# A change to a kernel

A Trainium2 kernel in raw Bass. Each change is traced through the code before it is run; then its result is given, and at the end why.

## The inputs

From the reference program:

~~~python
D_MODEL = 1024
BATCH = 1
SEQ = 2048
DEPTH = 1
DEC_BATCH = 8
DEC_SEQ = 8
PAST_LEN = 1024
PAGE_SIZE = 128
D_MIX = D_MODEL
H_M = 5
HD_M = 128
D_M = H_M * HD_M
H_A = 6
HD_A = 64
D_A = H_A * HD_A
CONV_W = 4
MLSTM_CHUNK = 64
DILATED_PATTERNS = ((128, 1), (512, 4), (2048, 16))
MAX_WINDOW = 2048
D_FF = ((8 * D_MODEL + 767) // 768) * 256
N_IN = 4 * D_M + 2 * H_M + 3 * D_A
EPS = 1e-6
kernel_name = "hymba_mlstm_dilated_swa_decoder_step"
_drawn_inputs = setup_inputs
def setup_inputs(seed: int = 0) -> dict:
    key = jax.random.key(seed)
    ks = jax.random.split(key, 24)
    f32 = jnp.float32
    wb = min(MAX_WINDOW, PAST_LEN)
    def nrm(k, shape, s=1.0):
        return s * jax.random.normal(k, shape, f32)
    return {
        "x_prompt": nrm(ks[0], (BATCH, SEQ, D_MODEL)),
        "x_sample": nrm(ks[1], (DEC_BATCH, DEC_SEQ, D_MODEL)),
        "cache_kv": nrm(ks[2], (DEPTH, DEC_BATCH, wb, 2, H_A, HD_A)),
        "state_C": nrm(ks[3], (DEPTH, DEC_BATCH, H_M, HD_M, HD_M), 0.05),
        "state_n": nrm(ks[4], (DEPTH, DEC_BATCH, H_M, HD_M), 0.1),
        "state_m": nrm(ks[5], (DEPTH, DEC_BATCH, H_M), 0.5),
        "state_conv": nrm(ks[6], (DEPTH, DEC_BATCH, CONV_W - 1, 2 * D_M)),
        "g_mix_pre": 1.0 + nrm(ks[7], (DEPTH, D_MODEL), 0.02),
        "g_mix_post": 1.0 + nrm(ks[8], (DEPTH, D_MODEL), 0.02),
        "g_ffn_pre": 1.0 + nrm(ks[9], (DEPTH, D_MODEL), 0.02),
        "g_ffn_post": 1.0 + nrm(ks[10], (DEPTH, D_MODEL), 0.02),
        "w_in": nrm(ks[11], (DEPTH, D_MODEL, N_IN), D_MODEL ** -0.5),
        "b_gates": jnp.concatenate(
            [nrm(ks[12], (DEPTH, H_M), 0.1),
             jnp.linspace(3.0, 6.0, H_M, dtype=f32)[None] + nrm(ks[13], (DEPTH, H_M), 0.1)], axis=-1),
        "w_conv": nrm(ks[14], (DEPTH, CONV_W, 2 * D_M), CONV_W ** -0.5),
        "g_mh": 1.0 + nrm(ks[15], (DEPTH, D_M), 0.02),
        "w_out": nrm(ks[16], (DEPTH, D_MIX, D_MODEL), D_MIX ** -0.5),
        "w_gate": nrm(ks[17], (DEPTH, D_MODEL, D_FF), D_MODEL ** -0.5),
        "w_up": nrm(ks[18], (DEPTH, D_MODEL, D_FF), D_MODEL ** -0.5),
        "w_down": nrm(ks[19], (DEPTH, D_FF, D_MODEL), D_FF ** -0.5),
    }
def setup_inputs(seed=0):
    import zlib
    import numpy as np
    out = dict(_drawn_inputs(seed))
    spreads = {}
    factors = {'g_mix_post': 3.604, 'g_ffn_pre': 3.429, 'g_ffn_post': 5.047, 'g_mh': 3.737}
    for name, (base, spread) in spreads.items():
        noise = np.random.default_rng([zlib.crc32(name.encode()), seed]).standard_normal(out[name].shape)
        drawn = base * np.exp(spread * noise) if base else spread * noise
        out[name] = __import__('jax').numpy.asarray(drawn.astype(out[name].dtype))
    for name, factor in factors.items():
        out[name] = (out[name] * factor).astype(out[name].dtype)
    return out
~~~

## The kernel

This version passes the check below. Parts that the changes do not touch are left out, as marked.

~~~python
from contextlib import ExitStack
import concourse.bass as bass
from concourse import mybir
F32 = mybir.dt.float32
BF16 = mybir.dt.bfloat16
ALU = mybir.AluOpType
ACT = mybir.ActivationFunctionType
ds = bass.ds
P = 128
D_MODEL = 1024
SEQ = 2048
DEC_BATCH = 8
DEC_SEQ = 8
PAST_LEN = 1024
H_M, HD_M = 5, 128
H_A, HD_A = 6, 64
D_M = H_M * HD_M
D_A = H_A * HD_A
CONV_W = 4
HIST = CONV_W - 1
# ... lines 21 to 24 left out
TILES = SEQ // P
SAMPLE_TILE = TILES
KT = D_MODEL // P
CHUNK = 512
CHUNKS = [(c * CHUNK, CHUNK) for c in range(SEQ // CHUNK)] + [(SEQ, NSAMP)]
NC = len(CHUNKS)
# ... lines 31 to 34 left out
PAIRS = H_A // 2
# ... lines 36 to 43 left out
CACHE_TILES = FAR_TILES + NEAR_TILES
KEYS = CACHE_TILES * P + DEC_SEQ
HT = H_A * DEC_SEQ
# ... lines 47 to 57 left out
class Sems:
    def __init__(self, nc):
        self._nc, self._taken = nc, []
    def new(self, *names):
        made = [self._nc.alloc_semaphore(name=n) for n in names]
        self._taken += made
        return made
# ... lines 65 to 79 left out
def product(pe, out, w_hi, w_lo, x_hi, x_lo, first, last, in_parts=False):
# ... lines 81 to 83 left out
DILATIONS = (1, 4, 16)
# ... lines 85 to 88 left out
VROW = 2 * 2 * (HD_A + 1)
def pattern_units():
    units = []
    for pair in range(PAIRS):
        for pat, dil in enumerate(DILATIONS):
# ... lines 94 to 102 left out
CLASSES = DILATIONS[2]
RUN = (P // CLASSES, P * DILATIONS[1] // CLASSES, P)
# ... lines 105 to 109 left out
def key_order(pat):
    run = RUN[pat]
    return [(n % run) * (P // run) + n // run for n in range(P)]
def query_tile(tokens, pat, r, b):
    dil = DILATIONS[pat]
    return tokens.rearrange("p (i r) -> p r i", r=dil)[:, r, b * P:(b + 1) * P]
def cached_rows(queue, g, tile, loaded, b, first):
    cols = slice(first, first + D_A)
    far = g.cache_kv[ds(b, 1), 0:FAR, cols].rearrange("o (f n r) c -> (o f) n r c", f=FAR_TILES, r=FAR_STRIDE)
    for f in range(FAR_TILES):
        queue.dma_start(tile[:, f, :], far[f, :, 0:DEC_SEQ, :]).then_inc(loaded, 16)
    near = g.cache_kv[ds(b, 1), FAR:, cols].rearrange("o (t p) c -> p (o t) c", p=P)
    queue.dma_start(tile[:, FAR_TILES:CACHE_TILES, :], near).then_inc(loaded, 16)
def stage_inputs_and_prompt_attention(nc, g, sems):
# ... lines 124 to 127 left out
    n_units = len(units)
    per_pair = n_units // PAIRS
    n_q, n_rows = NC, TILES + 1
    sequence_end = [max(u for u in range(n_units) if units[u][0:2] == (pair, pat)) + 1
# ... lines 132 to 138 stand in the diff
    stores_before = lambda slot, step: (step - slot + STAGES - 1) // STAGES
    with ExitStack() as ctx:
        sb = lambda n, s, d=F32, to=ctx: to.enter_context(nc.sbuf_tensor(n, s, d))
        pb = lambda n, w=CHUNK, to=ctx: to.enter_context(nc.psum_tensor(n, [P, w], F32))
        keys = g.a_keys[:, :].bitcast(BF16).rearrange("p (i q a n) -> p i q a n", i=2, q=PAIRS, a=2)
        k_hi, k_lo = keys[:, 0, :, :, :], keys[:, 1, :, :, :]
        raw_gates, raw_q, raw_kv = [g.a_w_raw[:, :, c0:c1] for c0, c1 in
                                    ((0, N_GATES), (N_GATES, N_GATES + D_A), (N_GATES + D_A, N_GATES + 3 * D_A))]
        q_area = [sb(f"a_x_then_q_st{i}", [P, NTOK]) for i in range(2)]
        q_st = [area[:, :].bitcast(BF16).rearrange("p (a n) -> p a n", a=2) for area in q_area]
        x = [q_area[i // 2][:, i % 2 * D_MODEL:(i % 2 + 1) * D_MODEL] for i in range(X_SLOTS)]
        gate_rows = [area[:, 2 * D_MODEL:] for area in q_area]
        xn_area = sb("a_xn_then_q_cls", [P, SEQ])
# ... lines 152 to 159 left out
        ps_q = [turned_then_q[:, i * CHUNK:(i + 1) * CHUNK] for i in range(2)]
        with ExitStack() as rows_scope:
# ... lines 162 to 164 left out
            kv = [sb(f"a_kv{i}", [P, 2 * D_A], to=rows_scope) for i in range(2)]
            vb = [g.a_vb[:, i * PAIRS * VROW:(i + 1) * PAIRS * VROW].rearrange("p (q i a c) -> p q i a c", q=PAIRS, i=2, a=2)
                  for i in range(2)]
            ps_k = [pb(f"a_ps_k{i}", to=rows_scope) for i in range(2)]
            ps_v = [pb(f"a_ps_v{i}", to=rows_scope) for i in range(2)]
            ps_kt = pb("a_ps_kt", 2 * CHUNK, rows_scope)
        v = [sb(f"a_v{i}", [P, TILES, VROW], BF16) for i in range(2)]
# ... lines 172 to 180 left out
        x_in = sems.new(*(f"a_x_in{i}" for i in range(X_SLOTS)))
        (gain_in, ident_in, gate_bias_in, pads_zeroed, power_ready, ss_ready, ms_ready, rstd_ready, xn_ready, turned_ready, hi_ready,
         turned_free, q_hi_split, q_split, gate_copied, gate_kept) = sems.new(
            "a_gain_in", "a_ident_in", "a_gate_bias_in", "a_pads_zeroed", "a_power_ready", "a_ss_ready", "a_ms_ready", "a_rstd_ready",
            "a_xn_ready", "a_turned_ready", "a_hi_ready", "a_turned_free", "a_q_hi_split", "a_q_split", "a_gate_copied", "a_gate_kept")
# ... lines 186 to 192 stand in the diff
         kv_done, k_turned, k_high, k_done, s_ready, s_done, exp_done, p_turned, p_high, p_done, pv_done, o_kept, q_sorted, low_kept) = sems.new(
# ... lines 194 to 219 stand in the diff
        with nc.Block() as block:
            @block.sync
            def _(sp):
                def load_x(t):
                    if t >= X_SLOTS:
                        sp.wait_ge(xn_ready, t - X_SLOTS + 1)
                    src = g.x_prompt[t * P:(t + 1) * P, :] if t < TILES else g.x_sample
                    sp.dma_start(x[t % X_SLOTS][0:rows_of(t), :], src).then_inc(x_in[t % X_SLOTS], 16)
# ... lines 228 to 244 left out
                for t in range(n_rows):
                    s, n = t % 2, rows_of(t)
                    if t + 6 < n_rows:
                        load_x(t + 6)
                    sp.wait_ge(rows_act, t + 1)
                    sp.wait_ge(kv_done, t + 1)
                    dst = g.kv_prompt[t * P:(t + 1) * P, :] if t < TILES else g.kv_sample
# ... lines 252 to 274 stand in the diff
                    sp.wait_ge(o_kept, 2 * step + 2)
                    sp.wait_ge(low_kept, 2 * step + 2)
                    rows = g.comb_dram[pat, :, pair * 2 * ROW:(pair + 1) * 2 * ROW]
                    rows = rows.rearrange("(b i r) c -> i b r c", i=P, r=dil)
                    dst = rows[:, 0, r0:r0 + n, :] if pat == 2 else rows[:, b0:b0 + n, r0, :]
                    src = stage[step % STAGES][:, 0:n, :, :].rearrange("p j a c -> p j (a c)")
                    sp.dma_start(dst, src).then_inc(store[step % STAGES], 16)
                    k = sequence_of(2 * step)
                    if k == len(sequence_end) - 1 and 2 * step == sequence_end[k - 1]:
                        sp.wait_ge(q_ready, PAIRS * n_q)
# ... lines 285 to 295 stand in the diff
            def _(pool):
                def sort_queries(pair, part):
                    if part == 0:
                        pool.wait_ge(q_done, (pair + 1) * n_q)
                        if pair:
                            pool.wait_ge(s_ready, pair * per_pair)
                    a, here = part // 4, slice(part % 4 * CLASSES // 4, (part % 4 + 1) * CLASSES // 4)
                    nc.gpsimd.tensor_copy(q_cls[:, a, :].rearrange("p (r i) -> p r i", r=CLASSES)[:, here, :],
                                          in_classes(q_st[pair % 2][:, a, 0:SEQ])[:, here, :]).then_inc(q_sorted, 1)
                def keep_low(u):
                    pair, pat, a, q_tiles = units[u]
                    step, n = u // 2, len(q_tiles)
                    if u % 2 == 0 and step >= STAGES:
                        pool.wait_ge(store[step % STAGES], step // STAGES * 16)
                    pool.wait_ge(s_done, u + 1)
                    nc.gpsimd.tensor_copy(stage[step % STAGES][:, 0:n, a, HD_A + 1], low[:, u % LOWS, 0:n]).then_inc(low_kept, 1)
# ... lines 312 to 324 left out
                    inverse_rms(t)
                for u in range(n_units):
                    keep_low(u)
# ... lines 328 to 339 stand in the diff
                    n = rows_of(t)
                    pe.wait_ge(xn_ready, t + 1)
                    if t:
# ... lines 343 to 346 left out
                def rows(t, ks=range(KT)):
# ... lines 348 to 353 left out
                    toks = slice(t * P, t * P + n)
                    for k in ks:
                        if t < 2:
                            pe.wait_ge(w_split, k + 1)
                        for out, cols in ((ps_k[s], slice(0, D_A)), (ps_v[s], slice(D_A, 2 * D_A + N_GATES))):
                            mm = product(nc.tensor, out[0:n, 0:cols.stop - cols.start], g.act_hi[:, k, toks], g.act_lo[:, k, toks],
# ... lines 360 to 377 left out
                def queries(pair, i, ks):
# ... lines 379 to 381 left out
                    if 0 in ks and nth >= 2:
                        pe.wait_ge(q_done, nth - 1)
                    cols = slice(pair * P, (pair + 1) * P)
# ... lines 385 to 389 left out
                def scores(u):
                    pair, pat, a, q_tiles = units[u]
                    if u % per_pair == 0:
                        pe.wait_ge(q_done, (pair + 1) * n_q if pair else 1)
                    if u == AHEAD:
                        pe.wait_ge(q_done, n_q)
# ... lines 396 to 400 left out
                    for r, b in q_tiles:
                        n = len(key_blocks(pat, r, b))
                        q = (q_cls[:, a, r * P:(r + 1) * P] if pat == 2 else
                             query_tile(q_st[pair % 2][:, a, 0:SEQ], pat, r, b))
                        for k, first in ((k_hi, True), (k_lo, False)):
                            mm = nc.tensor.matmul(ps_s[u % 2][:, at:at + n * P], q, key_run(k[:, pair, a, :], pat, r, b + 1 - n, n),
                                                  start=first, stop=not first)
                        at += n * P
                    mm.then_inc(s_ready, 1)
                def turn_probs(u):
                    pair, pat, a, q_tiles = units[u]
                    n = sum(len(key_blocks(pat, r, b)) for r, b in q_tiles)
# ... lines 413 to 418 left out
                    mm.then_inc(p_turned, 1)
                def weigh_values(u):
                    pair, pat, a, q_tiles = units[u]
# ... lines 422 to 429 stand in the diff
                    at = 0
                    for j, (r, b) in enumerate(q_tiles):
                        out = ps_o[u % 2][:, j * (HD_A + 1):(j + 1) * (HD_A + 1)]
                        blocks = key_blocks(pat, r, b)
                        for i, (kr, kb) in enumerate(blocks):
                            tile = v[k % 2][:, kb * DILATIONS[pat] + kr, :].rearrange("p (i a c) -> p i a c", i=2, a=2)
                            here = slice(at, at + P)
                            mm = product(nc.tensor, out, pt_hi[u % PT][:, here], pt_lo[u % PT][:, here], tile[:, 0, a, :],
                                         tile[:, 1, a, :], i == 0, i == len(blocks) - 1)
                            at += P
                    mm.then_inc(pv_done, 1)
# ... lines 441 to 477 left out
            def _(act):
# ... lines 479 to 502 left out
                def keep_rows(t):
# ... lines 504 to 510 left out
                    if t < TILES:
                        twice = ps_k[s][:, 0:D_A].rearrange("p (h d) -> p h d", h=H_A).unsqueeze(2).to_broadcast([P, H_A, 2, HD_A])
                        nc.scalar.activation(k_twice[s][:, :].rearrange("p (h i d) -> p h i d", h=H_A, i=2), twice,
                                             ACT.Copy).then_inc(rows_act, 1)
                    else:
                        nc.scalar.activation(kv[s][0:n, 0:D_A], ps_k[s][0:n, 0:D_A], ACT.Copy).then_inc(rows_act, 1)
                def keep_keys(t):
                    if t == 0:
# ... lines 519 to 534 stand in the diff
                    at = 0
                    for j, (r, b) in enumerate(q_tiles):
                        n = len(key_blocks(pat, r, b)) * P
                        here = probs[u % PROBS][:, at:at + n]
                        last = nc.scalar.activation(here, here, ACT.Exp, bias=low[:, u % LOWS, j:j + 1], scale=-1.0)
                        at += n
                    last.then_inc(exp_done, 1)
                def keep_probs(u):
                    pair, pat, a, q_tiles = units[u]
                    n = sum(len(key_blocks(pat, r, b)) for r, b in q_tiles) * P
                    act.wait_ge(p_turned, u + 1)
                    if u >= PT:
                        act.wait_ge(pv_done, u - PT + 1)
                    nc.scalar.activation(pt_hi[u % PT][:, 0:n], ps_t[u % 2][:, 0:n], ACT.Copy).then_inc(p_high, 1)
                def keep_output(u):
                    pair, pat, a, q_tiles = units[u]
                    n = len(q_tiles)
                    act.wait_ge(pv_done, u + 1)
# ... lines 553 to 557 left out
                def soften(part, step):
                    cols = SOFT_PARTS[part]
                    soft, f_rows = g.gates[SOFT_ROW:, cols], g.gates[F_GATE_ROW:GATE_ROWS, cols]
                    if step:
                        act.wait_ge(g.soft_done, part * 3 + step)
                    else:
                        act.wait_ge(gate_kept, -(-cols.stop // P))
# ... lines 565 to 598 left out
                keep_queries(0, 0)
                keep_gates(TILES)
                soften(1, 0)
                keep_queries(0, 1)
                soften(1, 1)
                keep_queries(0, 2)
# ... lines 605 to 607 left out
                for i in range(3, n_q):
                    keep_queries(0, i)
                keep_probs(0)
                for u in range(n_units):
                    if u + 2 < n_units:
                        exponentials(u + 2)
# ... lines 614 to 621 stand in the diff
                    nc.vector.memset(vb[s][:, :, 0, :, HD_A:], 1.0).then_inc(zeroed, 1)
                    nc.vector.memset(vb[s][:, :, 1, :, HD_A:], 0.0).then_inc(zeroed, 1)
                dve.wait_ge(zeroed, 4)
                def scale(t):
# ... lines 626 to 629 left out
                def keep_lower(t):
                    cols = slice(t * P, t * P + rows_of(t))
                    dve.wait_ge(hi_ready, t + 1)
                    nc.vector.tensor_tensor(g.act_lo[:, :, cols], turned[:, :, 0:rows_of(t)], g.act_hi[:, :, cols],
# ... lines 634 to 639 left out
                def split_q(half):
                    ks = slice(half * KT // 2, (half + 1) * KT // 2)
# ... lines 642 to 644 left out
                def keep_rows(t):
# ... lines 646 to 658 left out
                        return
                    nc.vector.tensor_copy(kv[s][0:n, D_A:], ps_v[s][0:n, 0:D_A]).then_inc(rows_dve, 1)
                    dve.wait_ge(rows_act, t + 1)
                    once = k_twice[s][:, :].rearrange("p (h i d) -> p h i d", h=H_A, i=2)[:, :, 0, :]
# ... lines 663 to 669 stand in the diff
                    nc.vector.tensor_tensor(vb[s][:, :, 1, :, 0:HD_A], rows, vb[s][:, :, 0, :, 0:HD_A], ALU.subtract).then_inc(v_done, 1)
                def keep_keys(t):
                    if t == TILES:
                        dve.wait_ge(k_turned, t + 1)
                        nc.vector.tensor_copy(g.k_new[:, :], ps_kt[:, 0:PAIRS * NSAMP]).then_inc(k_done, 1)
# ... lines 675 to 695 stand in the diff
                    if u == 0 or sequence_of(u - 1) != k:
                        dve.wait_ge(bias_in[k % 2], (k // 2 + 1) * 16)
                    if u >= LOWS:
                        dve.wait_ge(low_kept, u - LOWS + 1)
# ... lines 700 to 703 left out
                    for j, (r, b) in enumerate(q_tiles):
                        n = len(key_blocks(pat, r, b)) * P
                        off = BAND[pat] - n
                        last = nc.vector.tensor_tensor_reduce(
# ... lines 708 to 710 left out
                    last.then_inc(s_done, 1)
                def keep_probs(u):
                    pair, pat, a, q_tiles = units[u]
                    n = sum(len(key_blocks(pat, r, b)) for r, b in q_tiles) * P
                    dve.wait_ge(p_high, u + 1)
                    if u >= PT:
                        dve.wait_ge(pv_done, u - PT + 1)
# ... lines 718 to 727 left out
                for k in range(3, KT):
                    split(k)
                    if k == 6:
                        scale(2)
# ... lines 732 to 734 left out
                scale(3)
                keep_rows(0)
                for t in range(1, n_rows):
# ... lines 738 to 741 left out
                    if t + 3 < n_rows:
                        scale(t + 3)
                    if t + 3 == n_rows:
                        nc.vector.memset(g.q_pairs[:, :], 0.0)
                keep_keys(n_rows - 1)
                for i in range(3):
# ... lines 748 to 754 stand in the diff
                    keep_queries(0, i)
                mask_scores(2)
                keep_probs(0)
                for u in range(n_units):
                    if u + AHEAD < n_units:
# ... lines 760 to 767 stand in the diff
TAB_GAIN = TAB_CONV + 2 * CONV_W
TAB_HIST = TAB_GAIN + 1
TAB_N = TAB_HIST + 2 * DEC_BATCH * HIST
TAB = TAB_N + DEC_BATCH
K_SCALE = HD_M ** -0.5
ROW_W, ROW_E, ROW_M = 32, 64, 96
def stage_sample_and_gates(nc, g, sems):
    NEW = CACHE_TILES * P
    BIG = CHUNK // P
    with ExitStack() as ctx:
# ... lines 778 to 812 left out
        (k_in1, v_in0, v_in1, k_turned, big_hi, small_hi, big_done, small_done, q_high, ready, s_ready, s_done, exp_done,
         rden_done, p_done, p_turned, p_kept, o_ready, o_kept, o_turned, o_hi, o_lo) = sems.new(
# ... lines 815 to 817 left out
        (tab_in, carries_in, zeroed, gates_turned, tables_done, f_copied, lf_done, m_done, b_done, ends_done, decay_log,
         decay_exp, rows_exp, log_u_done, u_done, log_w_done, log_e_done, own_done, decay_ready, tok_ready, tok_done, out_dma) = sems.new(
# ... lines 820 to 822 left out
        k_in, v_in = [g.s_k_in0, k_in1], [v_in0, v_in1]
# ... lines 824 to 826 left out
        TOK_BANKS = [ps_big[0], ps_big[1], ps_small[1], ps_big[0], ps_big[1]]
# ... lines 828 to 832 left out
        with nc.Block() as block:
            @block.sync
            def _(sp):
                def keys(b):
                    cached_rows(sp, g, k_raw[b % 2], k_in[b % 2], b, 0)
                def values(b):
                    cached_rows(sp, g, v[b % 2], v_in[b % 2], b, D_A)
                    sp.dma_start(v[b % 2][0:DEC_SEQ, CACHE_TILES, :], g.kv_sample[ds(b * DEC_SEQ, DEC_SEQ), D_A:])\
                        .then_inc(v_in[b % 2], 16)
# ... lines 842 to 879 left out
            def _(pe):
# ... lines 881 to 909 left out
                def turn_k(b, slot, nth, pair):
# ... lines 911 to 915 left out
                    for tile in range(CACHE_TILES):
                        to = ps_big[bank] if tile < BIG else ps_small[bank]
# ... lines 918 to 941 left out
                def attend(b, slot, nth, more):
# ... lines 943 to 960 left out
                    for pair in range(PAIRS):
                        cols = slice(pair * P, (pair + 1) * P)
# ... lines 963 to 985 left out
            def _(act):
# ... lines 987 to 997 left out
                def token_row(at, src):
                    act.wait_ge(zeroed, 3)
                    scale = -1.0 if at == ROW_M else 1.0
                    nc.scalar.activation(stack[at:at + H_M, :], src, ACT.Exp, scale=scale).then_inc(rows_exp, 1)
                def attend(b, slot, nth, more):
                    act.wait_ge(p_turned, b + 1)
                    new = CACHE_TILES * HT
                    nc.scalar.activation(p_t[slot][:, 0:new], ps_p[:, 0:new], ACT.Copy)
                    nc.scalar.activation(p_t[slot][0:DEC_SEQ, new:], ps_p[0:DEC_SEQ, new:new + HT], ACT.Copy).then_inc(p_kept, 1)
# ... lines 1007 to 1031 left out
                for a in range(2):
                    rows = slice(a * HD_A, (a + 1) * HD_A)
                    out = ps_o[rows, 0:DEC_BATCH * HT].rearrange(by_head, q=PAIRS, a=2, t=DEC_SEQ)
                    for pair in range(PAIRS):
                        to = mix_a_hi[rows, pair * NSAMP:(pair + 1) * NSAMP].rearrange("p (b t) -> p b t", t=DEC_SEQ)
                        nc.scalar.activation(to, out[:, a, pair, :, :], ACT.Copy).then_inc(o_hi, 1)
            @block.vector
            def _(dve):
# ... lines 1040 to 1073 left out
                def keep_tables():
# ... lines 1075 to 1082 left out
                    for j in range(2):
                        at = TAB_HIST + j * DEC_BATCH * HIST
                        last = nc.vector.tensor_copy(tab[:, :, at:at + DEC_BATCH * HIST], hist[:, j, :, :])
                    last.then_inc(tables_done, 1)
# ... lines 1087 to 1096 left out
                def sample_maxima():
                    for s in range(DEC_BATCH):
                        here = slice(SEQ + s * DEC_SEQ, SEQ + (s + 1) * DEC_SEQ)
# ... lines 1100 to 1135 left out
                def keep_tokens(i):
# ... lines 1137 to 1139 left out
                    src = TOK_BANKS[i][0:n, 0:len(group) * P].rearrange("p (t q r) -> p r t q", t=len(group), q=TAB_SIZE)
                    dst = tab[0:n, :, group[0] * TAB_SIZE:(group[-1] + 1) * TAB_SIZE]
                    nc.vector.tensor_copy(dst.rearrange("p h (t q) -> p h t q", q=TAB_SIZE), src[:, 0:H_M, :, :]).then_inc(tok_done, 1)
# ... lines 1143 to 1180 left out
                for a in range(2):
                    rows = slice(a * HD_A, (a + 1) * HD_A)
                    out = ps_o[rows, 0:DEC_BATCH * HT].rearrange(by_head, q=PAIRS, a=2, t=DEC_SEQ)
                    for pair in range(PAIRS):
                        here = slice(pair * NSAMP, (pair + 1) * NSAMP)
# ... lines 1186 to 1189 left out
def pattern_rows(queue, g, tile, loaded, t):
    queue.dma_start(tile[:, :, :].rearrange("p (a h) c -> p a (h c)", a=len(DILATIONS)),
                    g.comb_dram[:, ds(t * P, P), :].rearrange("a p c -> p a c")).then_inc(loaded, 16)
def stage_mlstm(nc, g, sems):
# ... lines 1194 to 1197 left out
    with ExitStack() as ctx:
# ... lines 1199 to 1242 left out
        w_in = [g.m_w_in0, *sems.new("m_w_in1")]
        conv_dma = sems.new("m_conv_dma0", "m_conv_dma1")
        u_in, us_in, const_in, c_in, c_store, n_store, cp_store, np_store = sems.new(
            "m_u_in", "m_us_in", "m_const_in", "m_c_in", "m_c_store", "m_n_store", "m_cp_store", "m_np_store")
        g.last_stores = [(n_store, cp_store, np_store), (c_store,)]
        (w_hi_done, w_split, set_up, power_ready, hd_ready, u_ready, unit_ready, unit_kept, first_tap, taps_done, y_ready,
# ... lines 1249 to 1251 left out
         ml_done, fin_ready, fin_kept) = sems.new(
# ... lines 1253 to 1269 left out
        SAMPLE_COL = TILES * TAB_SIZE
# ... lines 1271 to 1277 left out
        with nc.Block() as block:
            @block.sync
            def _(sp):
# ... lines 1281 to 1288 left out
                for h in heads:
# ... lines 1290 to 1302 left out
                    for j in range(2):
                        sp.wait_ge(conv_kept, h * 2 + j + 1)
                        cols = slice(h * P + j * D_M, (h + 1) * P + j * D_M)
# ... lines 1306 to 1328 left out
            def _(pe):
# ... lines 1330 to 1370 left out
                def chunk(h, t):
                    s, here, base = t % 2, slice(t * P, (t + 1) * P), h * n_steps
# ... lines 1373 to 1470 left out
                def mix(tile, step, banks, with_high, with_low):
# ... lines 1472 to 1476 left out
                    for half, bank in enumerate(banks):
                        cols = slice(half * CHUNK, (half + 1) * CHUNK)
# ... lines 1479 to 1498 left out
            def _(act):
# ... lines 1500 to 1504 left out
                def keep_unit(h, i):
# ... lines 1506 to 1521 left out
                    nc.scalar.activation(y[i % 2][:, :], z[c % 2][:, 0:CHUNK], ACT.Copy,
                                         scale=hd[:, TAB_CONV + j * CONV_W:TAB_CONV + j * CONV_W + 1]).then_inc(first_tap, 1)
                def tanh_unit(h, i):
# ... lines 1525 to 1527 left out
                    nc.scalar.activation(th[i % 2][:, 0:n], y[i % 2][:, 0:n], ACT.Tanh,
                                         scale=1.0 if j == 0 else 1.0 / K_SCALE).then_inc(th_ready, 1)
# ... lines 1530 to 1534 left out
                def keep_rows(h, t):
                    act.wait_ge(rows_ready, h * n_all + t + 1)
                    if t < TILES:
                        after(act, hn_done, h * n_steps + max(t - V_SLOTS + 1, 0))
                        nc.scalar.activation(v1[:, t % V_SLOTS, 0:HD_M], rows_bank(h, t)[:, 0:P], ACT.Copy)
                        nc.scalar.activation(o_tanh[:, t % V_SLOTS, :], rows_bank(h, t)[:, P:2 * P], ACT.Tanh,
                                             scale=0.5).then_inc(rows_done, 1)
# ... lines 1542 to 1976 left out
PAIR = 2 * CHUNK
# ... lines 1978 to 1997 left out
    first = q * PAIR + second * CHUNK
    return x[:, HK:KT, first:first + CHUNK] if lower else x[:, 0:HK, first:first + CHUNK]
def stage_mix_out(nc, g, sems):
    HALVES = D_MODEL // CHUNK
    PAT = len(DILATIONS)
    AHEAD = 2
    STEPS = 9
    with ExitStack() as ctx:
# ... lines 2006 to 2044 left out
        with nc.Block() as block:
# ... lines 2046 to 2132 left out
            def _(act):
# ... lines 2134 to 2154 left out
                def step(t, s, n, nth, first, more):
# ... lines 2156 to 2176 left out
            def _(pool):
                nc.gpsimd.memset(power[:, :], -0.5).then_inc(power_ready, 1)
                pool.wait_ge(power_ready, 1)
                def step(t, s, n, nth, first, more):
# ... lines 2181 to 2189 left out
            def _(dve):
# ... lines 2191 to 2263 left out
                def step(t, s, n, nth, first, more):
# ... lines 2265 to 2284 left out
def stage_ffn(nc, g, sems):
    HALVES = D_MODEL // CHUNK
    NEAR, AWAY, SAMPLE = range(3)
# ... lines 2288 to 2298 left out
    with ExitStack() as ctx:
# ... lines 2300 to 2354 left out
        def h_all(h, i, rows):
            if rows == SAMPLE:
                return h[1][:, i * NSAMP:(i + 1) * NSAMP]
            first = i * PAIR + (CHUNK if rows == AWAY else 0)
            return h[0][:, first:first + CHUNK]
        def h_at(h, i, rows, n=0):
# ... lines 2361 to 2378 left out
        with nc.Block() as block:
            @block.sync
            def _(sp):
# ... lines 2382 to 2390 left out
                def load_x1(f):
# ... lines 2392 to 2394 left out
                    src = g.x1_dram[t * P:t * P + n, :]
# ... lines 2396 to 2426 left out
            def _(pe):
# ... lines 2428 to 2466 left out
                def unit(u):
# ... lines 2468 to 2471 left out
                    pe.wait_ge(kept, 3 * u + 1)
                    multiply(u, S2, one, False).then_inc(p_done, 1)
                    multiply(u, A12, bank2, True).then_inc(p_done, 1)
                    pe.wait_ge(kept, 3 * u + 3)
# ... lines 2476 to 2479 left out
                def down_tile(u, n, i):
# ... lines 2481 to 2483 left out
                    for half in range(HALVES):
                        cols = slice(half * CHUNK, (half + 1) * CHUNK)
# ... lines 2486 to 2488 left out
                def down_sample(u):
                    pe.wait_ge(h_done, row_at(u, SAMPLE))
                    for d in range(KT):
                        for i in range(PART):
                            cols = slice(d * P, (d + 1) * P)
# ... lines 2494 to 2496 left out
                def down(q, part):
                    u = q * HIDDEN_TILES + part * PART + PART - 1
                    first = down_at(q, part)
                    pe.wait_ge(down_low, u + 1)
                    if first:
                        pe.wait_ge(total_done, first)
# ... lines 2503 to 2508 left out
                    for n in range(2, PAIR_TILES):
# ... lines 2510 to 2513 left out
                        pe.wait_ge(total_done, first + n - 1)
# ... lines 2515 to 2517 left out
                    if q == 0:
                        pe.wait_ge(total_done, first + PAIR_TILES - 1)
# ... lines 2520 to 2533 left out
            def _(act):
# ... lines 2535 to 2566 left out
                def unit(u):
# ... lines 2568 to 2572 left out
                    nc.scalar.activation(near[v][:, :], bank1[v][:, :], ACT.Copy).then_inc(kept, 1)
# ... lines 2574 to 2579 left out
                    nc.scalar.activation(mid[v][:, :], bank3[:, :], ACT.Copy).then_inc(kept, 1)
# ... lines 2581 to 2589 left out
                    nc.scalar.activation(away[v][:, :], bank1[v][:, :], ACT.Copy).then_inc(kept, 1)
# ... lines 2591 to 2658 left out
            def _(dve):
# ... lines 2660 to 2712 left out
                def combine_near(u):
                    v = u % 2
                    dve.wait_ge(kept, 3 * u + 1)
                    dve.wait_ge(p_done, made(u, A12))
                    nc.vector.tensor_tensor(near[v][:, :], bank2[:, :], near[v][:, :], ALU.add).then_inc(combined, 1)
                def combine_mid(u):
                    v = u % 2
                    dve.wait_ge(kept, 3 * u + 2)
                    dve.wait_ge(p_done, made(u, S3))
                    nc.vector.tensor_tensor(mid[v][:, :], bank1[v][:, :], mid[v][:, :], ALU.add).then_inc(combined, 1)
                def combine_away(u):
                    v = u % 2
                    dve.wait_ge(kept, 3 * u + 3)
# ... lines 2726 to 2888 left out
def shape_constants():
# ... lines 2890 to 2898 left out
    for pat, dil in enumerate(DILATIONS):
# ... lines 2900 to 2914 left out
    chunk_of = np.concatenate([np.arange(SEQ) % P, a % DEC_SEQ]) != 0
# ... lines 2916 to 2923 left out
def build(nc, dram):
    with ExitStack() as ctx:
        sems = Sems(nc)
# ... lines 2927 to 2933 stand in the diff
        g.ident = sb(ctx, "ident", [P, P])
        act = sb(ctx, "act", [P, KT * NTOK])
        g.act_hi, g.act_lo = [act[:, i * KT * NTOK // 2:(i + 1) * KT * NTOK // 2].bitcast(BF16).rearrange("p (k n) -> p k n", k=KT)
# ... lines 2937 to 2939 left out
        with ExitStack() as kept, ExitStack() as mix:
            g.table = sb(kept, "table", [P, H_M, TAB])
            g.a_vb = g.m_w_raw0[:, :, :].rearrange("p k c -> p (k c)").bitcast(BF16)
            g.m_w_in0 = nc.alloc_semaphore(name="m_w_in0")
            g.k_new = sb(kept, "k_new_then_mix_s", [P, PAIRS * NSAMP])
            g.mix_s = [g.k_new[:, i * PAIRS * NSAMP // 2:(i + 1) * PAIRS * NSAMP // 2].bitcast(BF16) for i in range(2)]
            with ExitStack() as early:
                g.gates = sb(early, "gates", [SOFT_ROW + H_M, NTOK])
                g.soft_done = sems.new("g_soft_done")[0]
# ... lines 2949 to 2953 left out
                g.s_k_in0, g.s_bias_in = sems.new("s_k_in0", "s_bias_in")
                with ExitStack() as prompt:
                    g.a_keys = sb(prompt, "a_keys", [P, 2 * D_A * SEQ // P])
                    g.a_w_raw = g.a_keys[:, 0:KT * (2 * H_M + 3 * D_A)].rearrange("p (k c) -> p k c", k=KT)
                    g.a_w_in = sems.new(*(f"a_w_in{k}" for k in range(KT)))
                    stage_inputs_and_prompt_attention(nc, g, sems)
                stage_sample_and_gates(nc, g, sems)
                sems.give_back()
# ... lines 2962 to 2976 left out
            single0, single1, pair2, pair4 = sems.new("o_raw_in0", "o_raw_in1", "o_raw_in23", "o_raw_in45")
            g.o_raw_in = [(single0, 16), (single1, 16), (pair2, 32), (pair2, 32), (pair4, 32), (pair4, 32),
                          (single0, 32), (single1, 32)]
            g.o_w_hi_done, g.o_w_split, g.o_comb_in0, g.f_gate_in = sems.new("o_w_hi_done", "o_w_split", "o_comb_in0", "f_gate_in")
# ... lines 2981 to 2985 left out
            g.f_up_in, g.t_high, g.t_low, g.t_sums = sems.new("f_up_in", "f_t_high", "f_t_low", "f_t_sums")
            stage_mlstm(nc, g, sems)
            stage_mix_out(nc, g, sems)
            mix.close()
            stage_ffn(nc, g, sems)
# ... lines 2991 to 3007 left out
~~~

## The check

Each version is built for the chip and then run in the instruction-level simulator with its race detector on. The run must end, and the outputs must be finite and agree with the reference within bounds. A version can fail by a data race, a semaphore race, a deadlock, NaN or inf, wrong values, a read of memory that it has not written, or a refusal by the build. The simulator fills memory that was never written with NaN and refuses most reads of bytes that still belong to an earlier tile.

## Change 1, to the kernel above

~~~diff
--- before.py
+++ after.py
@@ -132,7 +132,9 @@
                     for pair in range(PAIRS) for pat in range(3)]
     sequence_of = lambda u: units[u][0] * 3 + units[u][1]
     rows_of = lambda t: P if t < TILES else NSAMP
-    value_loads = lambda k: sum(1 if i % 3 == 2 else CLASSES // 2 if i and i % 3 == 0 else CLASSES for i in range(k % 2, k + 1, 2))
+    value_loads = lambda k: sum(DILATIONS[1] if i % 3 == 1 else 1 for i in range(k % 2, k + 1, 2))
+    V_STORES = 1 + RUN[0]
+    Q_LAG = 2
     PT, PROBS, STAGES, AHEAD, LOWS, SORTS = 3, 3, 3, 3, 8, 8
     SOFT_AT = (13, 14, 15)
     SOFT_PARTS = (slice(0, 12 * P), slice(12 * P, NTOK))
@@ -186,7 +188,6 @@
         kv_store = sems.new("a_kv_store0", "a_kv_store1")
         v_store = sems.new("a_v_store0", "a_v_store1")
         v_in = sems.new("a_v_in0", "a_v_in1")
-        v_more, = sems.new("a_v_more")
         bias_in = sems.new("a_bias_in0", "a_bias_in1")
         store = sems.new(*(f"a_store{i}" for i in range(STAGES)))
         (w_hi_done, w_split, zeroed, q_ready, q_hi_done, q_done, rows_ready, rows_act, rows_dve, vh_done, v_done,
@@ -194,26 +195,35 @@
             "a_w_hi_done", "a_w_split", "a_zeroed", "a_q_ready", "a_q_hi_done", "a_q_done", "a_rows_ready",
             "a_rows_act", "a_rows_dve", "a_vh_done", "a_v_done", "a_kv_done", "a_k_turned", "a_k_high", "a_k_done", "a_s_ready",
             "a_s_done", "a_exp_done", "a_p_turned", "a_p_high", "a_p_done", "a_pv_done", "a_o_kept", "a_q_sorted", "a_low_kept")
+        def q_pieces(i):
+            n = CHUNKS[i][1]
+            return [(a, at, CHUNK // 2) for a in range(2) for at in (0, CHUNK // 2)] if n == CHUNK else [(a, 0, n) for a in range(2)]
+        def q_piece_at(pair, i, piece):
+            return sum(len(q_pieces(c)) for c in range(n_q)) * pair + sum(len(q_pieces(c)) for c in range(i)) + piece + 1
+        def q_kept_at(u, lag):
+            pair, at = u // per_pair, u % per_pair - (KT - 1) - lag
+            if pair == PAIRS - 1 or not 0 <= at < KT * (NC - 1):
+                return []
+            i, piece = at // KT, at % KT
+            kept = [(pair + 1, i, [piece])] if piece < len(q_pieces(i)) else []
+            return kept + [(pair + 1, NC - 1, range(2))] if i == NC - 2 and piece == len(q_pieces(i)) - 1 else kept
         def q_chunk_of(u):
             pair, at = u // per_pair, u % per_pair
             if pair == PAIRS - 1 or at > 4 * KT:
                 return None
             return (pair + 1, at // KT, at % KT) if at < 4 * KT else (pair + 1, NC - 1, None)
-        def load_values(queue, k, loaded, parts=range(CLASSES)):
+        def load_values(queue, k):
             pair, pat = k // 3, k % 3
-            rows, to = g.v_dram[:, pair * VROW:(pair + 1) * VROW], v[k % 2]
-            if pat == 2:
-                if 0 in parts:
-                    queue.dma_start(to[:, :, :], rows.rearrange("(i r) c -> i r c", r=CLASSES)).then_inc(loaded, 16)
-                return
-            by_a = rows.rearrange("(b i a r) c -> b a i r c", b=4, i=RUN[1], a=4)
-            by_r = rows.rearrange("(b i r) c -> r i b c", b=TILES, i=RUN[0])
-            for part in parts:
-                if pat == 1:
-                    b, a = part // 4, part % 4
-                    queue.dma_start(to[a * RUN[1]:(a + 1) * RUN[1], b * 4:(b + 1) * 4, :], by_a[b, a]).then_inc(loaded, 16)
-                else:
-                    queue.dma_start(to[part * RUN[0]:(part + 1) * RUN[0], :, :], by_r[part]).then_inc(loaded, 16)
+            to, loaded = v[k % 2], v_in[k % 2]
+            if pat == 0:
+                queue.dma_start(to[:, :, :], g.v_by_key[pair, :, :, :]).then_inc(loaded, 16)
+            elif pat == 1:
+                by_a = g.v_dram[pair, :, :].rearrange("(b i a r) c -> a i b (r c)", b=4, i=RUN[1], a=4)
+                for a in range(DILATIONS[1]):
+                    here = to[a * RUN[1]:(a + 1) * RUN[1], :, :].rearrange("p (b r) c -> p b (r c)", b=4)
+                    queue.dma_start(here, by_a[a]).then_inc(loaded, 16)
+            else:
+                queue.dma_start(to[:, :, :], g.v_dram[pair, :, :].rearrange("(i r) c -> i r c", r=CLASSES)).then_inc(loaded, 16)
         key_tile = lambda k, t: k.rearrange("p q a (r b i) -> p (q a) r b i", r=CLASSES, b=TILES)[:, :, :, t, :]
         turned_keys = ps_kt[:, 0:2 * D_A].rearrange("p (h i r) -> p h r i", h=H_A, r=CLASSES)
         turned_gates = ps_kt[0:GATE_ROWS, GATES_AT:GATES_AT + P]
@@ -252,23 +262,25 @@
                     sp.dma_start(dst, kv[s][0:n, :]).then_inc(kv_store[s], 16)
                     if t < TILES:
                         sp.wait_ge(v_done, t + 1)
-                        sp.dma_start(g.v_dram[t * P:(t + 1) * P, :], vb[s][:, :, :, :, :].rearrange("p q i a c -> p (q i a c)"))\
-                            .then_inc(v_store[s], 16)
+                        rows = vb[s][:, :, :, :, :].rearrange("p q i a c -> p q (i a c)")
+                        sp.dma_start(g.v_dram[:, t * P:(t + 1) * P, :].rearrange("q n c -> n q c"), rows).then_inc(v_store[s], 16)
+                        by_key = g.v_by_key[:, :, t, :].rearrange("q (r i) c -> i r q c", r=CLASSES)
+                        for i in range(RUN[0]):
+                            sp.dma_start(by_key[i], rows[i * CLASSES:(i + 1) * CLASSES, :, :]).then_inc(v_store[s], 16)
                 def penalties(k):
                     pair, pat = k // 3, k % 3
                     src = g.attn_bias[pair * 2:pair * 2 + 2, :, BAND_AT[pat]:BAND_AT[pat] + BAND[pat]].rearrange("h p c -> p h c")
                     sp.dma_start(bias[k % 2][:, :, 0:BAND[pat]], src).then_inc(bias_in[k % 2], 16)
                 for s in range(2):
-                    sp.wait_ge(v_store[s], TILES // 2 * 16)
+                    sp.wait_ge(v_store[s], TILES // 2 * V_STORES * 16)
                 sp.wait_ge(rows_ready, n_rows)
-                load_values(sp, 0, v_in[0], range(CLASSES // 2))
+                load_values(sp, 0)
                 for s in range(2):
                     sp.wait_ge(kv_store[s], (n_rows - s + 1) // 2 * 16)
                 sp.wait_ge(k_turned, n_rows)
                 penalties(0)
-                load_values(sp, 0, v_in[0], range(CLASSES // 2, CLASSES))
                 penalties(1)
-                load_values(sp, 1, v_in[1])
+                load_values(sp, 1)
                 for step in range(n_units // 2):
                     pair, pat, _, q_tiles = units[2 * step]
                     dil, (r0, b0), n = DILATIONS[pat], q_tiles[0], len(q_tiles)
@@ -285,11 +297,9 @@
                         cached_rows(sp, g, g.s_k_raw0, g.s_k_in0, 0, 0)
                         sp.dma_start(g.s_bias, g.sample_bias).then_inc(g.s_bias_in, 16)
                     if 1 <= k < len(sequence_end) - 1:
-                        nth, per_step = step - sequence_end[k - 1] // 2, CLASSES // 2 if pat == 2 else CLASSES // 4
-                        if nth == 0:
+                        if 2 * step == sequence_end[k - 1]:
                             penalties(k + 1)
-                        parts = range(nth * per_step, min((nth + 1) * per_step, CLASSES))
-                        load_values(sp, k + 1, v_in[(k + 1) % 2], parts[::2] if pat == 2 else parts)
+                            load_values(sp, k + 1)
                 for s in range(STAGES):
                     sp.wait_ge(store[s], stores_before(s, n_units // 2) * 16)
             @block.gpsimd
@@ -328,12 +338,6 @@
                     pair, at = u // per_pair, u % per_pair
                     if at < SORTS:
                         sort_queries(pair, at)
-                    k = sequence_of(u)
-                    nth = u - sequence_end[k - 1]
-                    if k % 3 == 2 and k + 1 < len(sequence_end) and AHEAD <= nth < AHEAD + 4:
-                        pool.wait_ge(pv_done, sequence_end[k - 1])
-                        first = (nth - AHEAD) * 4 + 1
-                        load_values(pool, k + 1, v_more, range(first, first + 4, 2))
             @block.tensor
             def _(pe):
                 def turn(t):
@@ -422,8 +426,6 @@
                     k = sequence_of(u)
                     if u == 0 or sequence_of(u - 1) != k:
                         pe.wait_ge(v_in[k % 2], value_loads(k) * 16)
-                        if k and k % 3 == 0:
-                            pe.wait_ge(v_more, k // 3 * CLASSES // 2 * 16)
                     pe.wait_ge(p_done, u + 1)
                     if u >= 2:
                         pe.wait_ge(o_kept, u - 1)
@@ -519,16 +521,17 @@
                         act.wait_ge(w_split, KT)
                         act.wait_ge(q_split, KT)
                     nc.scalar.activation(key_tile(k_hi, t), turned_keys, ACT.Copy).then_inc(k_high, 1)
-                def keep_queries(pair, i):
-                    nth, (c0, n) = pair * n_q + i, CHUNKS[i]
+                def keep_queries(pair, i, pieces=None):
+                    nth, c0 = pair * n_q + i, CHUNKS[i][0]
                     act.wait_ge(q_ready, nth + 1)
                     if pair >= 2 and i == 0:
                         act.wait_ge(s_ready, (pair - 1) * per_pair)
                         act.wait_ge(q_sorted, (pair - 1) * SORTS)
-                    for a in range(2):
-                        last = nc.scalar.activation(q_st[pair % 2][0:HD_A, a, c0:c0 + n],
-                                                    ps_q[nth % 2][a * HD_A:(a + 1) * HD_A, 0:n], ACT.Copy, scale=HD_A ** -0.5)
-                    last.then_inc(q_hi_done, 1)
+                    for piece in pieces or range(len(q_pieces(i))):
+                        a, at, n = q_pieces(i)[piece]
+                        nc.scalar.activation(q_st[pair % 2][0:HD_A, a, c0 + at:c0 + at + n],
+                                             ps_q[nth % 2][a * HD_A:(a + 1) * HD_A, at:at + n], ACT.Copy,
+                                             scale=HD_A ** -0.5).then_inc(q_hi_done, 1)
                 def exponentials(u):
                     pair, pat, a, q_tiles = units[u]
                     act.wait_ge(s_done, u + 1)
@@ -614,8 +617,8 @@
                     if u + 1 < n_units:
                         keep_probs(u + 1)
                     keep_output(u)
-                    if (chunk := q_chunk_of(u)) and chunk[2] in (KT - 1, None):
-                        keep_queries(chunk[0], chunk[1])
+                    for kept in q_kept_at(u, 0):
+                        keep_queries(*kept)
             @block.vector
             def _(dve):
                 for s in range(2):
@@ -663,7 +666,7 @@
                     nc.vector.tensor_copy(kv[s][:, 0:D_A].rearrange("p (h d) -> p h d", h=H_A), once).then_inc(kv_done, 1)
                     dve.wait_ge(rows_dve, t + 1)
                     if t >= 2:
-                        dve.wait_ge(v_store[s], t // 2 * 16)
+                        dve.wait_ge(v_store[s], t // 2 * V_STORES * 16)
                     rows = kv[s][:, D_A:].rearrange("p (q a d) -> p q a d", q=PAIRS, a=2)
                     nc.vector.tensor_copy(vb[s][:, :, 0, :, 0:HD_A], rows).then_inc(vh_done, 1)
                     dve.wait_ge(vh_done, t + 1)
@@ -675,21 +678,23 @@
                         return
                     dve.wait_ge(k_high, t + 1)
                     nc.vector.tensor_tensor(key_tile(k_lo, t), turned_keys, key_tile(k_hi, t), ALU.subtract).then_inc(k_done, 1)
-                def keep_queries(pair, i):
-                    nth, (c0, n) = pair * n_q + i, CHUNKS[i]
-                    dve.wait_ge(q_hi_done, nth + 1)
-                    st = q_st[pair % 2]
-                    for a in range(2):
-                        src = ps_q[nth % 2][a * HD_A:(a + 1) * HD_A, 0:n]
-                        last = nc.vector.scalar_tensor_tensor(st[HD_A:P, a, c0:c0 + n], src, HD_A ** -0.5, st[0:HD_A, a, c0:c0 + n],
+                def keep_queries(pair, i, pieces=None):
+                    nth, c0 = pair * n_q + i, CHUNKS[i][0]
+                    st, all_pieces = q_st[pair % 2], q_pieces(i)
+                    for piece in pieces or range(len(all_pieces)):
+                        a, at, n = all_pieces[piece]
+                        src, cols = ps_q[nth % 2][a * HD_A:(a + 1) * HD_A, at:at + n], slice(c0 + at, c0 + at + n)
+                        dve.wait_ge(q_hi_done, q_piece_at(pair, i, max(p for p in range(len(all_pieces)) if all_pieces[p][0] == a)))
+                        last = nc.vector.scalar_tensor_tensor(st[HD_A:P, a, cols], src, HD_A ** -0.5, st[0:HD_A, a, cols],
                                                               ALU.mult, ALU.subtract)
-                        if n < CHUNK:
+                        if i == NC - 1:
                             at = pair * (DEC_BATCH * HT + 2 * DEC_SEQ)
                             own = g.q_pairs[a * HD_A:(a + 1) * HD_A, at:at + DEC_BATCH * HT]
                             own = own.rearrange("p (b c) -> p b c", b=DEC_BATCH)[:, :, a * DEC_SEQ:(a + 1) * DEC_SEQ]
                             last = nc.vector.tensor_scalar(own, src.rearrange("p (b t) -> p b t", b=DEC_BATCH), HD_A ** -0.5, None,
                                                            ALU.mult)
-                    last.then_inc(q_done, 1)
+                        if piece == len(all_pieces) - 1:
+                            last.then_inc(q_done, 1)
                 def mask_scores(u):
                     pair, pat, a, q_tiles = units[u]
                     k = sequence_of(u)
@@ -748,7 +753,7 @@
                     keep_queries(0, i)
                 for s in range(2):
                     dve.wait_ge(kv_store[s], (n_rows - s + 1) // 2 * 16)
-                    dve.wait_ge(v_store[s], TILES // 2 * 16)
+                    dve.wait_ge(v_store[s], TILES // 2 * V_STORES * 16)
                 mask_scores(0)
                 mask_scores(1)
                 for i in range(3, n_q):
@@ -760,8 +765,8 @@
                         mask_scores(u + AHEAD)
                     if u + 1 < n_units:
                         keep_probs(u + 1)
-                    if (chunk := q_chunk_of(u)) and chunk[2] in (KT - 1, None):
-                        keep_queries(chunk[0], chunk[1])
+                    for kept in q_kept_at(u, Q_LAG):
+                        keep_queries(*kept)
 TAB_LOG, TAB_SIZE = 0, 4
 TAB_DECAY = (TILES + 1) * TAB_SIZE
 TAB_CONV = TAB_DECAY + SEGMENTS
@@ -2927,7 +2932,8 @@
         g = Program(dram)
         internal = lambda name, shape, d=F32: nc.dram_tensor(name, shape, d, kind="Internal").ap()
         g.u_dram = internal("u_rows", (H_M, NTOK))
-        g.v_dram = internal("v_rows", (SEQ, PAIRS * VROW), BF16)
+        g.v_dram = internal("v_rows", (PAIRS, SEQ, VROW), BF16)
+        g.v_by_key = internal("v_by_key", (PAIRS, P, TILES, VROW), BF16)
         g.comb_dram = internal("pattern_rows", (len(DILATIONS), SEQ, H_A * ROW))
         g.x1_dram = internal("x1_rows", (NTOK, D_MODEL))
         sb = lambda scope, n, s, d=F32: scope.enter_context(nc.sbuf_tensor(n, s, d))
~~~

### Trace

1. Hunks in order.
- Constants: `value_loads` rewritten; `V_STORES = 1 + RUN[0]`, `Q_LAG = 2` new.
- Semaphore `v_more` removed.
- `q_pieces`, `q_piece_at`, `q_kept_at` new; `load_values` rewritten, with all loads on `v_in`.
- SP row loop: `v_dram` store reshaped, eight `v_by_key` stores added on `v_store[s]`. `load_values(sp, 0)` is no longer split around the kv waits.
- SP step loop: one whole load per sequence.
- Pool loads removed, with their `pv_done` wait; PE's wait on `v_more` removed.
- ACT `keep_queries` in pieces, `q_hi_done` per piece.
- DVE waits scaled by `V_STORES`; DVE `keep_queries` in pieces, two units behind ACT.
- DRAM: `v_dram` becomes (3, 2048, 260); `v_by_key` is (3, 128, 16, 260).

2. Do the `v_by_key` stores place rows where pattern 0 expects them? RUN = (8, 32, 128), CLASSES = 16, VROW = 260. The old load put token b*128 + i*16 + r on partition r*8 + i of tile b. The new store views `"q (r i) c -> i r q c"`, so `by_key[i]` is [16, 3, 260] at key r*8 + i. Its source `rows[i * CLASSES:(i + 1) * CLASSES]` holds tokens t*128 + i*16 + r. For i=0, r=1: token t*128+1 to key 8. For i=7, r=15: token t*128+127 to key 127. i in 0..7 and r in 0..15 cover all 128 keys, and t all 16 tiles, so every byte is written before the load. The mapping equals the old one.

3. Pattern 1: `"(b i a r) c -> a i b (r c)"` has token b*512 + i*16 + a*4 + r. Destination partition is a*32 + i and tile b*4 + r, as in the old `by_a[b, a]`. Strides of r (260) and c (1) merge; on chip tiles 4b..4b+3 are contiguous too, so both sides are [32, 4, 1040]. SBUF partition steps are only in dim 0, as the Trainium skill's DMA page demands. Pattern 2 is the old form with the pair axis split off. Shapes agree.

4. Counts on `v_store`. Each t < 16 issues 1 + 8 = 9 DMAs, 144 per t. At t=2 DVE waits 1*144 on slot 0, at t=15 7*144 = 1008 on slot 1. Can a later store fill an early count? The next store on that slot needs `sp.wait_ge(v_done, t + 1)`, which DVE raises after the wait. So each wait meets the whole sum of what has been issued. Final waits: 8*144 = 1152, on SP before any load and on DVE before proceeding. Reuse of `vb` and the DRAM read-after-write are both ordered.

5. Counts on `v_in`. value_loads: k=0 →1, k=1 →4, k=2 →2, k=3 →5, k=4 →6, k=8 →1+1+4+1+1 = 8. `load_values` issues 1, 4, 1, 1, 4, 1, ... on slot k%2, so the sums match. Removing the Pool loads takes `pv_done >= sequence_end[k-1]` with it. What now protects `v[(k+1) % 2]`, read by sequence k-1? At 2*step == sequence_end[k-1], SP has passed `sp.wait_ge(o_kept, 2 * step + 2)`; ACT's `keep_output` waits `pv_done` u+1 first. All values of sequence k-1 are therefore consumed, and PE is past its wait on that slot. Loads 2..8 come from k=1..7, 0 and 1 up front. Nothing is missed or repeated.

6. Partitions 64..127 of `v[0]` are now loaded before the `kv_store` and `k_turned` waits. Does `v[0]` lie over `kv` or another tile of `rows_scope`? The address order is in left-out lines. The old first half already wrote partitions 0..63 of every tile column at this point. `kv` rows for t=15 span 128 partitions and for t=16 span 0..63, and `k_twice` for t=15 spans 128. Any overlap with these would already touch the lower half in the passing version. What remains is a tenant used late only above partition 63, which no printed line shows.

7. Query pieces. A 512 chunk gives (0,0,256), (0,256,256), (1,0,256), (1,256,256); the sample chunk gives two of 64. Per pair 18. `q_piece_at(0,0,1)` = 2, `(0,4,1)` = 18, `(1,0,1)` = 20. ACT increments in pair, chunk, piece order, initially `keep_queries(0, 0..4)` in full, so the numbers agree. `pieces or range(...)` is never given an empty list.

8. Schedule in the loop. The old condition `AHEAD <= nth < AHEAD + 4` needed at least seven units in pattern 2. Capacity of 512 scores per bank gives 16 + 16 + 8 = 40 per pair, an estimate since `pattern_units` is partly absent. ACT keeps chunk i at units 8i+7..8i+10, the sample chunk at 34; DVE at 8i+9..8i+12, the last at 36. Thus all pieces fit before 40.

9. Can the lag deadlock? PE chunk i+2 starts at 8i+16 and waits `q_done` of chunk i, made at DVE unit 8i+12. The sample chunk at 32 waits chunk 2, made at 28. DVE at unit 9 wants ACT's unit 8, which wants `pv_done` 9, hence DVE `keep_probs(8)` from its iteration 7. For the next pair `scores(40)` waits `q_done` 10, made at the end of DVE iteration 36. That iteration needs scores 39 and turned probabilities 37. If PE runs scores AHEAD units early, these precede its iteration 37. PE's loop is left out, so its exact order is not confirmed, but one unit of margin appears.

10. ACT and DVE now read one `ps_q` bank concurrently. Is it a bank conflict? DVE waits on the last piece with the same `a`: for a=0, piece 1. ACT may then be reading a=1, partitions 64..127, while DVE reads 0..63. The PSUM page states that different quadrants of a bank may be accessed together; the halves are quadrants 0-1 and 2-3. Within one half the wait separates the engines. For the sample chunk the waits are pieces 0 and 1, and DVE's extra `tensor_scalar` stays in its own half.

11. Is the DVE code itself sound? `at` is rebound in the sample branch, but `src` and `cols` are built before and the next piece unpacks anew. `q_done` is raised only at the last piece, on the last instruction, after ACT's last read, so PE's overwrite of the bank is guarded. For pair 2, `act.wait_ge(s_ready, ...)` and `q_sorted` still precede the first overwrite of `q_st[0]`; later pieces follow on the same engine. Operands keep their old partitions and dtypes.

12. Weighing. Layout, store and load counts, slot reuse and piece numbers close. The riskiest new access is the shared `ps_q` bank, closed by the `max(p ...)` in DVE's `q_hi_done` wait. Residual doubt lies in PE's unseen loop order and the unseen tile addresses under `v[0]`. The forecast is a pass.

Verdict before the run: it passes the check (chance of passing: 86 in 100).

### Result

The version passed the check. It also gave the right result on a Trainium2 chip.

## Why change 1 passed

A near version failed with a data race:

~~~text
PsumBankConflict: PSUM bank conflict (core 0): DVE READ(a_turned_then_q) and the earlier Activation READ(a_turned_then_q) both use PSUM bank 0, partitions 0-31, and nothing orders them: the earlier instruction is Activation instruction #106 and engine DVE is only synchronized with Activation instructions through #105.
Prior Instruction I-5758 : ACT Activation out=[dt.bfloat16@a_x_then_q_st0_set+256:[[4224, 64], [1, 256]]] in=[dt.float32@a_turned_then_q_set+256:[[1024, 64], [1, 256]], 0, 0.125, 0] func=ActivationFunctionType.Copy  update:S[a_q_hi_done]++1
[cut]
~~~

From that version to this one (the hunks that bear on the fault; 4 others are left out):

~~~diff
--- before.py
+++ after.py
@@ -687,5 +685,5 @@
                         a, at, n = all_pieces[piece]
                         src, cols = ps_q[nth % 2][a * HD_A:(a + 1) * HD_A, at:at + n], slice(c0 + at, c0 + at + n)
-                        dve.wait_ge(q_hi_done, q_piece_at(pair, i, piece))
+                        dve.wait_ge(q_hi_done, q_piece_at(pair, i, max(p for p in range(len(all_pieces)) if all_pieces[p][0] == a)))
                         last = nc.vector.scalar_tensor_tensor(st[HD_A:P, a, cols], src, HD_A ** -0.5, st[0:HD_A, a, cols],
                                                               ALU.mult, ALU.subtract)
~~~

The easiest place to break was the shared `ps_q` bank. The earlier kernel raised `q_hi_done` once per chunk, after ACT had copied both halves, so DVE never met ACT there. Now ACT raises it per piece, and two pieces share each partition half: (0, 0, 256) and (0, 256, 256) both read partitions 0..63.

What keeps it right is DVE's wait on `q_piece_at(pair, i, max(p for p in range(len(all_pieces)) if all_pieces[p][0] == a))`. For a=0 in chunk 0 of pair 0 that is 2, so ACT has finished with that half. ACT may then read only partitions 64..127, which are other quadrants.

The near version waited on `q_piece_at(pair, i, piece)`, which is 1 for piece 0. Its message names the ACT read at `+256` over 64 partitions, which is piece 1, as #106, with DVE synchronized only through #105. DVE's read is likely piece 0. The columns are disjoint, but bank 0 and partitions 0-31 are shared.

The rule comes from the message and from the Trainium skill's PSUM page: two engines may not access one bank and 32-partition quadrant at the same time, reads against reads included. By that page the near version could raise `PSUM_COLLISION` on a chip, if the two reads met in time; no chip run of it is shown.

The trace in hindsight. Step 10 decided it: it asked about the bank conflict, found the wait on the last piece with the same `a`, and separated the halves as quadrants 0-1 and 2-3. Recounted: 9 stores or 144 per row tile, waits of 144, 1008 and 1152, value loads 1, 4, 2, 5, 6 and 8, pieces 2, 18 and 20, and DVE's last piece at unit 36.

Step 6 rested on left-out addresses, step 8 on an estimate of 40 units, and step 9 on PE's left-out loop. The simulator pass settles that this build neither deadlocks nor races there; it does not confirm the figure 40.

To carry over. When a PSUM evacuation shared by two engines is cut into pieces with a semaphore count each, check that the second engine waits for the first engine's last piece in the same bank and 32-partition quadrant, even where the columns are disjoint and both only read.
